# A change to a kernel

A Trainium2 kernel in raw Bass. Each change is traced through the code before it is run; then its result is given, and at the end why.

## The inputs

From the reference program:

~~~python
D_MODEL = 1024
BATCH = 1
SEQ = 1024
DEPTH = 1
DEC_BATCH = 8
DEC_SEQ = 4
PAST_LEN = 2048
PAGE_SIZE = 128
HEAD_DIM = 64
RWKV_DIM = D_MODEL // 2
RWKV_HEADS = RWKV_DIM // HEAD_DIM
DECAY_RANK = 64
ICLR_RANK = 64
GATE_RANK = 128
RWKV_COLS = 3 * RWKV_DIM + DECAY_RANK + ICLR_RANK + GATE_RANK
NSA_DIM = D_MODEL // 2
NSA_HEADS = NSA_DIM // HEAD_DIM
NSA_KV_HEADS = 2
NSA_GROUP = NSA_HEADS // NSA_KV_HEADS
KV_DIM = NSA_KV_HEADS * HEAD_DIM
NSA_COLS = NSA_DIM + 6 * KV_DIM + 3 * NSA_HEADS
MERGE_COLS = 2 * D_MODEL
IN_COLS = RWKV_COLS + NSA_COLS + MERGE_COLS
CMP_LEN = 32
CMP_STRIDE = 16
CMP_HIDDEN = 2 * HEAD_DIM
SEL_BLOCK = 64
SEL_TOPK = 16
WINDOW = 512
Q_BLOCK = 128
D_FF = ((8 * D_MODEL // 3 + 127) // 128) * 128
CONV_W = 3
RMS_EPS = 1e-6
GN_EPS = 64e-5
FORCE_BONUS = 1e4
NEG_BIG = 1e9
kernel_name = 'hybrid_rwkv7_nsa_convglu_step'
~~~

The reference program's inputs, by name, type and shape:

~~~text
x_prompt: float32 [1, 1024, 1024]
x_sample: float32 [8, 4, 1024]
cache_k_cmp: float32 [1, 160, 128, 2, 64]
cache_v_cmp: float32 [1, 160, 128, 2, 64]
cache_k_sel: float32 [1, 160, 128, 2, 64]
cache_v_sel: float32 [1, 160, 128, 2, 64]
cache_k_win: float32 [1, 8, 512, 2, 64]
cache_v_win: float32 [1, 8, 512, 2, 64]
state_rwkv_shift: float32 [1, 8, 1792]
state_rwkv_wkv: float32 [1, 8, 8, 64, 64]
state_ffn_conv: float32 [1, 8, 2, 2816]
page_table: int32 [8, 16]
c_prompt: float32 [1, 1024]
c_sample: float32 [8, 1024]
w_ada: float32 [1, 1024, 6144]
b_ada: float32 [1, 6144]
norm_mix: float32 [1, 1024]
norm_ffn: float32 [1, 1024]
w_in: float32 [1, 1024, 5144]
rwkv_mu: float32 [1, 1792]
rwkv_w0: float32 [1, 512]
rwkv_w2: float32 [1, 64, 512]
rwkv_a0: float32 [1, 512]
rwkv_a2: float32 [1, 64, 512]
rwkv_g2: float32 [1, 128, 512]
rwkv_kk: float32 [1, 512]
rwkv_ka: float32 [1, 512]
rwkv_rk: float32 [1, 8, 64]
rwkv_lnw: float32 [1, 512]
rwkv_lnb: float32 [1, 512]
nsa_qn: float32 [1, 64]
nsa_kcn: float32 [1, 64]
nsa_ksn: float32 [1, 64]
nsa_kwn: float32 [1, 64]
cmp_k_w1: float32 [1, 32, 64, 128]
cmp_k_pe: float32 [1, 32, 64]
cmp_k_w2: float32 [1, 128, 64]
cmp_v_w1: float32 [1, 32, 64, 128]
cmp_v_pe: float32 [1, 32, 64]
cmp_v_w2: float32 [1, 128, 64]
w_pa: float32 [1, 512, 1024]
w_pb: float32 [1, 512, 1024]
w_o: float32 [1, 1024, 1024]
ffn_w_up: float32 [1, 1024, 5632]
ffn_conv_w: float32 [1, 3, 2816]
ffn_conv_b: float32 [1, 2816]
ffn_w_down: float32 [1, 2816, 1024]
~~~

## The kernel

This version passes the check below. Parts that the changes do not touch are left out, as marked.

~~~python
from contextlib import ExitStack
import numpy as np
import concourse.bass as bass
from concourse import mybir
ALU = mybir.AluOpType
ACT = mybir.ActivationFunctionType
F32 = mybir.dt.float32
F32R = mybir.dt.float32r
I32 = mybir.dt.int32
AX = mybir.AxisListType.X
D = 1024
SEQ = 1024
# ... lines 13 to 50 left out
def shape_constants():
# ... lines 52 to 73 left out
    lhs = np.zeros((128, 128))
    lhs[32], lhs[33] = 1.0, -(p % 4)
# ... lines 76 to 107 left out
    row = ((p % 64)[:, None] // 4 == np.arange(8)[None]) * 1.0
# ... lines 109 to 125 left out
def split(nc, engine, source, hi, lo, done, count):
    engine.tensor_copy(hi, source).then_inc(done, 1)
    engine.wait_ge(done, count + 1)
    engine.tensor_tensor(lo, source, hi.bitcast(F32), ALU.subtract).then_inc(done, 1)
# ... lines 130 to 137 left out
        mm = nc.tensor.matmul(out[at:at + 32, :], S["cT"][:, k, :], wa[:, k, :], start=(k < 4), stop=(k >= 4))
# ... lines 139 to 155 left out
def norm_in(nc, A, S, main):
    with ExitStack() as ctx:
# ... lines 158 to 184 left out
        with nc.Block() as block:
# ... lines 186 to 255 left out
            def _(pool):
                for k in range(KC):
                    pool.wait_ge(w_hi, k + 1)
                    nc.gpsimd.tensor_tensor(S["wn"][1][:, k, :], wn[k % 3], S["wn"][0][:, k, :].bitcast(F32),
                                            ALU.subtract).then_inc(w_lo, 1)
            @block.vector
            def _(dve):
# ... lines 263 to 294 left out
                def h_low(i):
                    dve.wait_ge(S["h_hi"], i + 1)
                    nc.vector.tensor_tensor(HP[1][:, i % 2, :, :], S["hT"][:, :, 128 * i:128 * i + 128], HP[0][:, i % 2, :, :].bitcast(F32),
                                            ALU.subtract).then_inc(S["h_lo"], 1)
# ... lines 299 to 365 left out
def project_nsa(nc, A, S, main, O, gate_dram):
    with ExitStack() as ctx:
        sb = lambda n, s: ctx.enter_context(nc.sbuf_tensor(n, s, F32))
        ps = lambda n, s: ctx.enter_context(nc.psum_tensor(n, s, F32))
# ... lines 370 to 395 left out
        with nc.Block() as block:
            @block.sync
            def _(sp):
# ... lines 399 to 415 left out
                for i, (t0, n) in enumerate(TILES):
# ... lines 417 to 423 left out
                    if i == 8:
# ... lines 425 to 428 left out
                        for kind in range(2):
                            src = (O["kc"], O["vc"])[kind][0].rearrange("(m r) c -> m r c", r=16)
                            for g in range(2):
                                dst = raw_prompt(S, kind)[:, 1024 * g:1024 * g + 1024]
# ... lines 433 to 436 left out
                    for (op, os), c in outs:
                        dst = op[t0:t0 + n, :] if i < 8 else os[:, :]
                        sp.dma_start(dst, P[0:n, i % 2, c:c + 128]).then_inc(out_done[i % 2], 16)
# ... lines 440 to 542 left out
            def _(dve):
# ... lines 544 to 552 left out
                def h_rest(i):
                    t0, n = TILES[i]
                    dve.wait_ge(h_hi, i + 1)
                    nc.vector.tensor_tensor(HP[1][:, i % 2, :, 0:n], S["hT"][:, :, t0:t0 + n],
                                            HP[0][:, i % 2, :, 0:n].bitcast(F32), ALU.subtract).then_inc(h_lo, 1)
                for i, (t0, n) in enumerate(TILES):
# ... lines 559 to 591 left out
                    elif m >= 0:
                        at = 4 * (m % 2)
                        part = S[sets[m]][1][:, at:at + 4, :]
# ... lines 595 to 610 left out
def load_pages(nc, sp, S, pool, page, dst, done):
    row = sp.value_load(S["table"][0:1, page:page + 1], min_val=0, max_val=POOL - 1)
    sp.dma_start(dst, pool[bass.ds(row, 1), :, :].rearrange("a p n -> p (a n)")).then_inc(done, 16)
# ... lines 614 to 619 left out
def compress(nc, A, S, main, O):
    with ExitStack() as ctx:
        sb = lambda n, s: ctx.enter_context(nc.sbuf_tensor(n, s, F32))
        ps = lambda n, s: ctx.enter_context(nc.psum_tensor(n, s, F32))
        stage = ctx.enter_context(StageSemaphores(nc))
        sem = lambda n: main.enter_context(nc.semaphore(n))
        X, pe_col = S["cx"], S["cpe"]
# ... lines 627 to 639 left out
        U = sb("cu", [128, 2, 2, 256])
# ... lines 641 to 647 left out
        pX = ps("pX", [128, 2, 8, 64])
# ... lines 649 to 674 left out
        with nc.Block() as block:
# ... lines 676 to 856 left out
            def _(dve):
# ... lines 858 to 867 left out
                for kind in range(2):
                    for g in range(2):
                        dve.wait_ge(xp_t, 2 * kind + g + 1)
                        nc.vector.tensor_copy(turned_prompt(S, kind)[:, g, :, 0:64], pX[:, g]).then_inc(xp_done, 1)
# ... lines 872 to 913 left out
                def weights_low(kind):
                    dve.wait_ge(w_high, kind + 1)
                    dve.wait_ge(conv, kind + 1)
                    nc.vector.tensor_tensor(w1_lo[kind][:, :, :], w1[kind][:, :, :], w1_hi[kind][:, :, :].bitcast(F32),
                                            ALU.subtract).then_inc(w_low, 1)
                def pages_low(m):
# ... lines 920 to 922 left out
                    for g in range(2):
                        dve.wait_ge(x_high, 2 * m + g + 1)
                        nc.vector.tensor_tensor(by_step(low_of(slot, kind, half), g), by_step(rows_of(slot, kind, half), g),
                                                high_of(m, g).bitcast(F32), ALU.subtract).then_inc(x_low, 1)
# ... lines 927 to 943 left out
def attend_prompt(nc, A, S, main, O):
    with ExitStack() as ctx:
        sb = lambda n, s: ctx.enter_context(nc.sbuf_tensor(n, s, F32))
        ps = lambda n, s: ctx.enter_context(nc.psum_tensor(n, s, F32))
# ... lines 948 to 950 left out
        SEL, WINB, CMP = 0, 1, 2
# ... lines 952 to 962 left out
        r3 = pages[0:64, 14336:14336 + NBLK * NBLK].rearrange("p (a b) -> p a b", b=NBLK)
        rows = [slice(32 * s, 32 * s + 32) for s in range(4)]
        pS, pT, pO = ps("ps_p", [128, 4, 512]), ps("pt_psum_p", [128, 3, 512]), ps("po_p", [128, 512])
        tab, ready, scored, shifted, biased, probs, turned, valued, inverted, scaled, folded, queried, chain = (
            sem(f"ap_{n}") for n in ("tab", "ready", "scored", "shifted", "biased", "probs", "turned", "valued", "inverted", "scaled", "folded",
                                     "queried", "chain"))
        out = [sem(f"ap_out{n}") for n in range(3)]
        s_neg, s_probs, s_weighed, s_ranked = (sem(f"ap_sample_{n}") for n in ("neg", "probs", "weighed", "ranked"))
        steps = [(i, br) for i in range(7, -1, -1) for br in (CMP, WINB, SEL)]
        NS = len(steps)
        slope = lambda h: 2.0 ** -(h + 1)
        def extent(n):
            i, br = steps[n]
            if br == CMP:
                return 0, NCMP_P
            first = 0 if br == SEL else max(0, i - 4)
            return first, (i + 1 - first) * 128
        def held(n):
            i, br = steps[n]
            if br == CMP:
                return probs_c
            nk = extent(n)[1]
            at = 0 if br == WINB else 1024 * min(5, i + 1)
            return pages[:, at:at + 8 * nk].rearrange("p (h n) -> p h n", h=8)
        blocks = lambda n: -(-extent(n)[1] // 128)
        pieces = lambda n: -(-extent(n)[1] // 512)
        def keys(n, g):
            i, br = steps[n]
            half = slice(64 * g, 64 * g + 64)
            first, nk = extent(n)
            if br == CMP:
                return S["ckT"][half, 8, 0:NCMP_P]
            return (S["ksT"], S["kwT"])[br][half, first * 128:first * 128 + nk]
        def values(n, g, b):
            i, br = steps[n]
            half = slice(64 * g, 64 * g + 64)
            if br == CMP:
                return S["cv"][0:NCMP_P, 8, half]
            return (S["vs"], S["vw"])[br][:, extent(n)[0] + b, half]
        def table(n):
            i, br = steps[n]
            nk = extent(n)[1]
            if br == CMP:
# ... lines 1006 to 1008 left out
        sample_events = {1: ("begin",), 2: ("gates",), 3: ("scores",), 4: ("exp",), 5: ("factor", "weigh"), 6: ("turn", "sums"),
                         7: ("score", "equal"), 8: ("values", "lower", "count"), 9: ("greater", "more"), 10: ("rank",), 11: ("rows",)}
        order = []
        for s in range(NS + 2):
            scores = [[("score", s, j, c, g) for g in range(2)] for j in range(4) for c in range(pieces(s))] if s < NS else []
            prob = [[("exp", s - 1, h)] for h in range(8)] if 1 <= s <= NS else []
            value = []
            if s >= 2:
                n = s - 2
                nb = blocks(n)
                for b in range(nb + 2):
                    value.append([("turn", n, b, g) for g in range(2)] if b < nb else [])
                    if b >= 2:
                        value[-1].append(("value", n, b - 2))
                if steps[n][1] == SEL:
                    value.append([("fold", n)])
            if prob:
                for pair in range(3):
                    prob[2 * pair + 2].append(("invert", s - 1, pair))
                prob.append([("invert", s - 1, 3)])
            sample = [[("sample", x)] for x in sample_events.get(s, ())]
            lanes = [x for x in (scores, prob, value, sample) if x]
            place = lambda x, k: (0.85 if x is prob else 0.8 if x is value else 1.0) * (k + 0.5) / len(x) + (0.2 if x is value else 0.0)
# ... lines 1032 to 1036 left out
        kinds_of = {"score": [("score",), ("sample", "scores"), ("sample", "values")], "exp": [("exp",)], "turn": [("turn",)],
                    "ring": [("turn",)] + [("sample", x) for x in ("gates", "turn", "sums", "rows")], "value": [("value",)]}
        for name, kinds in kinds_of.items():
            nth[name] = {e: n for n, e in enumerate(e for e in order if e[:1] in kinds or e in kinds)}
        score_at, prob_at, turn_at, ring_at, value_at = (nth[k] for k in ("score", "exp", "turn", "ring", "value"))
        last_turn = lambda n: ring_at[("turn", n, blocks(n) - 1, 1)] + 1
        by_act = lambda e: ring_at[e] % 3 < 2
        free = {3: steps.index((7, SEL)), 2: steps.index((4, SEL)), 1: steps.index((2, SEL))}
        last_value = lambda n: value_at[("value", n, blocks(n) - 1)] + 1
        def load_slot(engine, arrived, b, some):
            for q in some:
                load_pages(nc, engine, S, A["pool_kv"], b * PAGES + q, S["kv"][slot(b)][:, q, :], S[arrived][slot(b)])
        win_copy = main.enter_context(nc.semaphore("win_copy"))
        with nc.Block() as block:
            @block.sync
            def _(sp):
                sp.dma_start(dist[:, :], A["c_attp"]).then_inc(tab, 16)
                sp.dma_start(S["c_atts"][:, :], A["c_atts"]).then_inc(S["atts_in"], 16)
                for new, old in (("kw", "win_k"), ("vw", "win_v")):
                    sp.dma_start(O[new][1][:, 0:WIN - DS, :], A[old][:, DS:WIN, :]).then_inc(win_copy, 16)
                for b in (3, 2, 1):
                    sp.wait_ge(turned, last_turn(free[b]))
                    if b == 3:
                        sp.wait_ge(s_ranked, 1)
                    load_slot(sp, "kv_sp", b, range(PAGES))
                    if b == 2:
                        sp.wait_ge(valued, last_value(free[2]))
                        for w in (1, 3):
                            sp.dma_start(S["kw"][w], A["win_kT"][w]).then_inc(S["kw_in"][w], 16)
                sp.wait_ge(queried, 1)
                sp.wait_ge(scored, len(score_at))
                load_slot(sp, "kv_sp", 0, range(0, PAGES, 2))
                sp.wait_ge(win_copy, 32)
            @block.gpsimd
            def _(pool):
                for h in range(8):
                    nc.gpsimd.memset(slopes[:, h:h + 1], -slope(h)).then_inc(ready, 1)
                for e in order:
                    if e == ("exp", free[2] + 3, 0):
                        pool.wait_ge(valued, last_value(free[2]))
                        for w in (1, 3):
                            pool.dma_start(S["vw_rows"][w], A["win_v"][w].rearrange("(c p) d -> p c d", p=128)).then_inc(S["vw_in"][w], 16)
                    if e[0] == "exp":
                        _, n, h = e
                        i, br = steps[n]
                        x = held(n)[:, h, 0:extent(n)[1]]
                        gate = 3 * h + (1, 2, 0)[br]
                        pool.wait_ge(inverted, 4 * n + h // 2 + 1)
# ... lines 1085 to 1087 left out
            def _(pe):
# ... lines 1089 to 1138 left out
                for e in order:
# ... lines 1140 to 1142 left out
                    elif e[0] == "score":
                        _, _, j, c, g = e
                        i, br = steps[n]
# ... lines 1146 to 1151 left out
                    elif e[0] == "turn":
                        _, _, b, g = e
                        t = ring(e)
                        pe.wait_ge(scaled, prob_at[("exp", n, 4 * g + 3)] + 1)
# ... lines 1156 to 1160 left out
                    elif e[0] == "value":
# ... lines 1162 to 1164 left out
                        br = steps[n][1]
                        if b == 0 and br == CMP and turn >= 1:
                            pe.wait_ge(folded, turn)
                        for g in range(2):
                            r = ring_at[("turn", n, b, g)]
                            pe.wait_ge(out[r % 3], r // 3 + 1)
                            mm = nc.tensor.matmul(pO[64 * g:64 * g + 64, :], values(n, g, b),
                                                  PT[0:w, turn_at[("turn", n, b, g)] % 6, :], start=(br == CMP and b == 0),
                                                  stop=(br == SEL and b == blocks(n) - 1))
                        mm.then_inc(valued, 1)
            @block.scalar
            def _(act):
                def sample(e):
                    if e[1] == "exp":
                        act.wait_ge(s_neg, 1)
                        for gg in range(2):
                            nc.scalar.activation(Pc[:, gg, :], Pc[:, gg, :], ACT.Exp, bias=neg[:, gg:gg + 1], scale=C["slope"],
# ... lines 1182 to 1187 left out
                for e in order:
# ... lines 1189 to 1191 left out
                    elif e[0] == "exp":
# ... lines 1193 to 1199 left out
                    elif e[0] == "turn" and by_act(e):
# ... lines 1201 to 1203 left out
                        if t >= 6:
                            act.wait_ge(valued, (t - 6) // 2 + 1)
                        nc.scalar.activation(PT[0:w, t % 6, :], pT[0:w, r % 3, :], ACT.Copy).then_inc(out[r % 3], 1)
            @block.vector
            def _(dve):
# ... lines 1209 to 1214 left out
                for g in range(2):
                    half = slice(64 * g, 64 * g + 64)
                    dst = S["qblk"][half, :, 16 * g:16 * g + 16].rearrange("p b (j t) -> p j b t", t=4)
                    for j in range(4):
                        last = nc.vector.tensor_copy(dst[:, j], S["qT"][half, j, SEQ:T].rearrange("p (b t) -> p b t", t=4))
# ... lines 1220 to 1289 left out
                for e in order:
# ... lines 1291 to 1294 left out
                    i, br = steps[n]
# ... lines 1296 to 1315 left out
                    elif e[0] == "invert":
                        part = sums[:, n % 4, 2 * e[2]:2 * e[2] + 2]
                        dve.wait_ge(probs, prob_at[("exp", n, 2 * e[2] + 1)] + 1)
                        link(nc.vector.tensor_scalar(part, part, 1e-30, None, ALU.max))
                        nc.vector.reciprocal(part, part).then_inc(inverted, 1)
                    elif e[0] == "turn" and not by_act(e):
# ... lines 1322 to 1324 left out
                        if t >= 6:
                            dve.wait_ge(valued, (t - 6) // 2 + 1)
                        nc.vector.tensor_copy(PT[0:w, t % 6, :], pT[0:w, r % 3, :]).then_inc(out[r % 3], 1)
                    elif e[0] == "fold":
                        dve.wait_ge(valued, last_value(n))
                        nc.vector.tensor_copy(S["ybT"][:, :, i * 128:i * 128 + 128],
                                              pO[:, :].rearrange("p (j q) -> p j q", j=4)).then_inc(folded, 1)
def attend_samples(nc, A, S, main):
    with ExitStack() as ctx:
        sb = lambda n, s: ctx.enter_context(nc.sbuf_tensor(n, s, F32))
        ps = lambda n, s: ctx.enter_context(nc.psum_tensor(n, s, F32))
# ... lines 1336 to 1346 left out
        scored, neg_ok, probs, turned, valued, merged, chain = (
            sem(f"as_{n}") for n in ("scored", "neg", "probs", "turned", "valued", "merged", "chain"))
# ... lines 1349 to 1353 left out
        late_in = {(part, queue): main.enter_context(nc.semaphore(f"late_{part}_{queue}"))
                   for part, by in (("k", keys_by), ("v", rows_by)) for queue in by}
        def late_part(eng, queue, part, b):
            half = slice(0, 128) if part == "k" else slice(128, 256)
            for q in (keys_by if part == "k" else rows_by)[queue]:
# ... lines 1359 to 1361 left out
                eng.dma_start(KV[slot(b)][:, q, half], source).then_inc(late_in[part, queue], 16)
# ... lines 1363 to 1370 left out
        for br, gg in UNITS:
# ... lines 1372 to 1377 left out
        with nc.Block() as block:
            @block.sync
            def _(sp):
# ... lines 1381 to 1389 left out
                for part in "kv":
                    sp.wait_ge(*((scored, scores_at["sel", 0] - 3) if part == "k" else (valued, at["sel", 0] + 1)))
# ... lines 1392 to 1394 left out
            def _(pool):
# ... lines 1396 to 1403 left out
                pool.wait_ge(valued, at["win", 0] + 1)
                for b in range(4, NB):
                    window(b)
                for part in "kv":
                    pool.wait_ge(*((scored, scores_at["sel", 0] - 3) if part == "k" else (valued, at["sel", 0] + 1)))
# ... lines 1409 to 1411 left out
            def _(pe):
# ... lines 1413 to 1458 left out
                def values(br, gg):
# ... lines 1460 to 1479 left out
                    mm.then_inc(valued, 1)
# ... lines 1481 to 1511 left out
            def _(act):
# ... lines 1513 to 1524 left out
                def evict(br, gg):
                    for c in range(len(BATCH[br])):
                        e = ("turn", br, gg, c)
                        if by_act(e):
                            r = spot[e]
                            act.wait_ge(turned, r + 1)
                            if gg:
                                act.wait_ge(valued, at[br, 0] + 1)
# ... lines 1533 to 1535 left out
                def output(gg):
                    r = spot[("out", gg)]
                    act.wait_ge(turned, r + 1)
                    for g in range(2):
                        dst = S["ybT"][64 * g:64 * g + 64, :, SEQ + 16 * gg:SEQ + 16 * gg + 16]
                        dst = dst.rearrange("p j (s t) -> p j s t", t=4)
# ... lines 1542 to 1562 left out
            def _(dve):
# ... lines 1564 to 1591 left out
                def merge_unit(br, gg):
                    u = at[br, gg]
                    dve.wait_ge(valued, u + 1)
# ... lines 1595 to 1598 left out
                def evict(br, gg):
                    for c in range(len(BATCH[br])):
                        e = ("turn", br, gg, c)
                        if not by_act(e):
                            r = spot[e]
                            dve.wait_ge(turned, r + 1)
                            if gg:
                                dve.wait_ge(valued, at[br, 0] + 1)
# ... lines 1607 to 1625 left out
def weight_ring(nc, S, main):
    S["w_raw"] = S["ring"].enter_context(nc.sbuf_tensor("w_raw", [128, 2, 1024], F32, side="right"))
# ... lines 1628 to 1630 left out
def load_block(sp, S, n, source):
# ... lines 1632 to 1634 left out
    dst = S["w_raw"][:, n % 2, 0:rows * width].rearrange("p (k n) -> p k n", n=width)
    sp.dma_start(dst, source).then_inc(S["w_in"][n % 2], 16)
def split_block(nc, pool, S, n, size=1024):
# ... lines 1638 to 1741 left out
        mm = nc.tensor.matmul(out[0:n, 2 * i:2 * i + 2], squares[:, t0:t0 + n], S["headsum"][:, 0:128:64], start=True, stop=True)
# ... lines 1743 to 1751 left out
def rwkv_pairs(nc, A, S, R, slots, KR, BK, V, O):
    with ExitStack() as ctx:
# ... lines 1754 to 1780 left out
        with nc.Block() as block:
# ... lines 1782 to 1807 left out
            def _(pe):
# ... lines 1809 to 1823 left out
                def across(lhs, rhs):
                    for i in range(3):
                        mm = nc.tensor.matmul(pA[:, i, 0:PIECE], lhs, rhs[:, i * PIECE:(i + 1) * PIECE], start=True, stop=True)
# ... lines 1827 to 1914 left out
            def _(dve):
# ... lines 1916 to 1923 left out
                def mix_head(n, dst):
                    dve.wait_ge(head_old, n + 1)
                    rwkv_mixed(nc, R, dst, out_of(n), n, slice(0, 2)).then_inc(head_mix, 1)
                def mix_tail(n, dst):
                    dve.wait_ge(tail_old, n + 1)
                    rwkv_mixed(nc, R, dst, out_of(n), n, slice(2, 3)).then_inc(tail_mix, 1)
                    dve.wait_ge(head_mix, n + 1)
                    dve.wait_ge(tail_mix, n + 1)
                def mix(n, dst):
                    mix_head(n, dst)
                    mix_tail(n, dst)
# ... lines 1935 to 1943 left out
                for i in range(3):
                    for q in range(KC):
                        dve.wait_ge(hi_ready, KC * i + q + 1)
                        nc.vector.tensor_tensor(h_lo[:, q, span(i)], hT[:, q, span(i)], h_hi[:, q, span(i)].bitcast(F32),
                                                ALU.subtract).then_inc(h_split, 1)
                    if i == 0:
                        dve.wait_ge(first_high, 1)
                        nc.vector.tensor_tensor(S["w_lo"][:, 0, :], S["w_raw"][:, 0, :], S["w_hi"][:, 0, :].bitcast(F32),
                                                ALU.subtract).then_inc(S["w_split"], 2)
# ... lines 1953 to 2001 left out
def rwkv_chunks(nc, R, S, sets, RB, BKT, QV, GH, O, loads_of):
    with ExitStack() as ctx:
# ... lines 2004 to 2006 left out
        U, AT, L, Y, X, XT = (slot(i) for i in (2, 3, 4, 5, 6, 7))
        spare = S["w_raw"][:, :, :].rearrange("p a n -> p (a n)")
        MT, RH = (spare[:, 1024 * k:1024 * k + 1024].rearrange("p (c t) -> p c t", t=64) for k in range(2))
        KTB = RB[:, 0:2, :].rearrange("p s n -> p (s n)").rearrange("p (c w) -> p c w", w=128)
        Sn = RB[:, 8, 0:512].rearrange("p (b c) -> p b c", b=NB)
        ktm = RB[:, 8, 512:768].rearrange("p (b t) -> p b t", t=32)
        rts = RB[:, 8, 768:832]
        Zm = ctx.enter_context(nc.sbuf_tensor("zm", [128, NB, 128], F32))
        hr = [slice(0, 64), slice(64, 128)]
        early, late = [slice(0, 32), slice(64, 96)], [slice(32, 64), slice(96, 128)]
        a_mm, a_out, masked_, y_mm, y_out, x_mm, x_out, chain = (
            sem(f"rc_{n}") for n in ("amm", "aout", "masked", "ymm", "yout", "xmm", "xout", "chain"))
        f_mm, f_out = [sem("rc_fmm0"), sem("rc_fmm1")], [sem("rc_fout0"), sem("rc_fout1")]
        pq_mm, pa_out, pd_out, u_mm, u_out, o_mm, o_out, sa_mm, zm_ok, us_mm, ys_ok, sn_read, sn_ok, ktm_ok = (
            sem(f"rc_{n}") for n in ("pqmm", "paout", "pdout", "umm", "uout", "omm", "oout", "samm", "zm", "usmm", "ys", "snread",
                                     "sn", "ktm"))
        LAST = len(PAIR_ORDER) - 1
        def arrived(n):
            return R["pair_in"][(n - 1) % 2], 16 * sum(len(loads_of(m)) for m in range((n - 1) % 2, n, 2))
        groups = [range(0, 8), range(8, 16), range(16, 17)]
        sl = [slice(0, 8), slice(8, 16), slice(16, 17)]
# ... lines 2028 to 2031 left out
        pX = [cols(2, 0, 8), cols(3, 0, 8), cols(4, 0, 1)]
        pXT = [cols(0, 0, 8), cols(1, 0, 8), cols(4, 1, 1)]
        steps = [(0, 0), (0, 1), (0, 2), (1, 0), (1, 2), (1, 1)] + [(lv, g) for lv in range(2, 6) for g in range(2)]
        x_at = {s: n + 1 for n, s in enumerate(steps)}
        y_at = {s: n + 1 for n, s in enumerate([(1, 0), (1, 1), (1, 2)] + [(lv, g) for lv in range(2, 6) for g in range(2)])}
        mask_at = {(lv + 1, g): n + 1 for n, (lv, g) in enumerate(s for s in steps if s != (1, 2) and s[0] < 5)}
# ... lines 2038 to 2042 left out
        class Pair:
# ... lines 2044 to 2048 left out
            def x_at(self, s):
                return len(steps) * self.n + x_at[s]
            def x_product(self, s):
                return (len(steps) - 3) * self.n + x_at[s] - 3
# ... lines 2053 to 2069 left out
        with nc.Block() as block:
            @block.sync
            def _(sp):
# ... lines 2073 to 2076 left out
                for P in pairs:
# ... lines 2078 to 2080 left out
                    for dst, source in loads_of(P.n):
                        sp.dma_start(dst, source).then_inc(R["pair_in"][P.n % 2], 16)
# ... lines 2083 to 2092 left out
            def _(pe):
                def advance(P, c):
# ... lines 2095 to 2101 left out
                    for h in range(2):
                        mm = nc.tensor.matmul(o[hr[h], :], MT[hr[h], c, :], U[hr[h], c, :], start=True, stop=True)
                    mm.then_inc(u_mm, 1)
                def output(P, c):
# ... lines 2106 to 2112 left out
                    for h in range(2):
                        mm = nc.tensor.matmul(o[hr[h], :], U[hr[h], c, :], RH[hr[h], c, :], start=True, stop=True)
                    if c in (7, 15) or (c == 11 and P.n == LAST):
                        mm.then_inc(o_mm, 1)
                for P in pairs:
                    Q = pairs[P.n - 1] if P.n else None
                    def each(g, dst, lhs, rhs):
                        for c in groups[g]:
                            for h in range(2):
                                mm = nc.tensor.matmul(dst[hr[h], c - 8 * g, :], lhs(hr[h], c), rhs(hr[h], c), start=True, stop=True)
                        return mm
# ... lines 2124 to 2130 left out
                    def turn_k(g):
                        b = open_fill("kt", g)
                        close_fill(each(g, cols(b, 0, 8), lambda r, c: P.KR[r, c, 0, :], lambda r, c: R["id64"][r, :]), "kt", g)
                    def gram(q):
                        banks = [open_fill("g", q, h) for h in range(2)]
                        for c in range(4 * q, min(4 * q + 4, NCH)):
                            for h in range(2):
                                o = 128 * (c - 4 * q)
                                mm = nc.tensor.matmul(pB[:, banks[h], o:o + 128], P.BK[hr[h], c].rearrange("p w t -> p (w t)"),
                                                      P.KR[hr[h], c].rearrange("p w t -> p (w t)"), start=True, stop=True)
# ... lines 2141 to 2156 left out
                    def from_values(g):
# ... lines 2158 to 2161 left out
                        for c in groups[g]:
                            for h in range(2):
                                mm = nc.tensor.matmul(o[hr[h], c - 8 * g, :], GH[64:128, c, h, 0:64], QV[64:128, c, h, :],
                                                      start=True, stop=True)
                        close_fill(mm, "bv", g)
                    def pq(j):
# ... lines 2168 to 2170 left out
                        if j == 1:
                            pe.wait_ge(x_out, P.x_at((5, 1)))
                        if j % 2 == 0:
                            pe.wait_ge(x_out, P.x_at((5, j // 2)))
# ... lines 2175 to 2177 left out
                        for c in range(4 * j, 4 * j + 4):
                            for h in range(2):
                                o = (c % 4) * 128
                                mm = nc.tensor.matmul(pB[0:64, b + h, o:o + 128], XT[hr[h], c, :], KTB[hr[h], c, :],
                                                      start=True, stop=True)
                        mm.then_inc(pq_mm, 1)
                    def transition(g):
# ... lines 2185 to 2189 left out
                        for c in groups[g]:
                            for h in range(2):
                                mm = nc.tensor.matmul(o[hr[h], c - 8 * g, :], GH[0:64, c, h, 0:64], BKT[0:64, c, hr[h]],
                                                      start=True, stop=True)
                        close_fill(mm, "mt", g)
                    def reader(g):
# ... lines 2196 to 2198 left out
                        for c in groups[g]:
                            for h in range(2):
                                mm = nc.tensor.matmul(o[hr[h], c - 8 * g, :], GH[0:64, c, h, 0:64], GH[0:64, c, h, 64:128],
                                                      start=True, stop=True)
                        close_fill(mm, "rh", g)
                    def sources(g):
# ... lines 2205 to 2208 left out
                        for c in groups[g]:
                            for h in range(2):
                                mm = nc.tensor.matmul(o[hr[h], c - 8 * g, :], BKT[:, c, hr[h]], QV[:, c, h, :], start=True, stop=True)
                        close_fill(mm, "n", g)
                    def inside(g):
                        b = open_fill("yf", g)
                        o = cols(b, 0, 8)
                        for c in groups[g]:
                            for h in range(2):
                                mm = nc.tensor.matmul(o[hr[h], c - 8 * g, :], QV[:, c, h, :], GH[:, c, h, 64:128], start=True, stop=True)
# ... lines 2219 to 2221 left out
                    each(0, pAT[0], lambda r, c: P.BK[r, c, 0, :], lambda r, c: P.KR[r, c, 0, :])
                    if Q:
                        pe.wait_ge(ys_ok, P.n)
                    each(0, pAN[0], lambda r, c: P.KR[r, c, 0, :], lambda r, c: P.BK[r, c, 0, :]).then_inc(a_mm, 1)
# ... lines 2226 to 2228 left out
                    each(1, pAT[1], lambda r, c: P.BK[r, c, 0, :], lambda r, c: P.KR[r, c, 0, :])
                    each(1, pAN[1], lambda r, c: P.KR[r, c, 0, :], lambda r, c: P.BK[r, c, 0, :]).then_inc(a_mm, 1)
                    if Q:
                        advance(Q, 8)
                    each(2, pAT[2], lambda r, c: P.BK[r, c, 0, :], lambda r, c: P.KR[r, c, 0, :])
                    each(2, pAN[2], lambda r, c: P.KR[r, c, 0, :], lambda r, c: P.BK[r, c, 0, :]).then_inc(a_mm, 1)
# ... lines 2235 to 2238 left out
                    def product(lv, g):
                        pe.wait_ge(masked_, P.mask_at((lv, g)))
                        if lv == 1:
                            pe.wait_ge(a_out, 3 * P.n + g + 1)
                        pe.wait_ge(x_out, P.x_at((lv - 1, g)))
                        if lv == 5:
                            for c in groups[g]:
                                for h in range(2):
                                    mm = nc.tensor.matmul(pY[g][late[h], c - 8 * g, 0:32], L[early[h], c, 32:64], X[early[h], c, 0:32],
# ... lines 2248 to 2250 left out
                        each(g, pY[g], lambda r, c: L[r, c, :], lambda r, c: X[r, c, :]).then_inc(y_mm, 1)
                    def correction(lv, g):
                        pe.wait_ge(y_out, P.y_at((lv, g)))
                        if lv == 5:
                            for c in groups[g]:
                                for h in range(2):
                                    mm = nc.tensor.matmul(pXT[g][early[h], c - 8 * g, 32:64], Y[late[h], c, 0:32], XT[late[h], c, 32:64],
                                                          start=True, stop=True)
                            mm.then_inc(x_mm, 1)
                            return
                        each(g, pX[g], lambda r, c: XT[r, c, :], lambda r, c: Y[r, c, :])
                        each(g, pXT[g], lambda r, c: Y[r, c, :], lambda r, c: XT[r, c, :]).then_inc(x_mm, 1)
                    product(1, 0)
                    product(1, 1)
                    product(1, 2)
                    gram(0)
                    if Q:
                        advance(Q, 10)
                    pe.wait_ge(y_out, P.y_at((1, 2)))
                    correction(1, 0)
# ... lines 2271 to 2273 left out
                    pe.wait_ge(x_out, P.x_at((1, 2)))
# ... lines 2275 to 2326 left out
                    for h in range(2):
                        for q in range(NB):
                            mm = nc.tensor.matmul(pB[64 * h:64 * h + 32, b, 0:64], ktm[hr[h], q, :], P.sT[hr[h], q, :],
# ... lines 2330 to 2341 left out
                    for h in range(2):
                        mm = nc.tensor.matmul(pB[0:64, 3 - h, 0:64], XT[hr[h], 16, :], rts[hr[h], :], start=True, stop=True)
# ... lines 2344 to 2353 left out
                    for h in range(2):
                        mm = nc.tensor.matmul(pB[hr[h], 1, :].rearrange("p (b v) -> p b v", b=NB), BKT[:, 16, hr[h]], Zm[:, :, hr[h]],
                                              start=True, stop=True)
                    mm.then_inc(us_mm, 1)
                    for h in range(2):
                        nc.tensor.matmul(pB[hr[h], 2, 128:160], QV[:, 16, h, :], GH[:, 16, h, 64:96], start=True, stop=False)
                    advance(P, 6)
                    for h in range(2):
                        for q in range(NB):
                            mm = nc.tensor.matmul(pB[hr[h], 2, 128 + 4 * q:132 + 4 * q], P.sT[hr[h], q, :],
                                                  P.KR[hr[h], 16, 1, 4 * q:4 * q + 4], start=False, stop=(q == NB - 1))
# ... lines 2365 to 2378 left out
            def _(act):
                for P in pairs:
                    def entries(g):
                        act.wait_ge(a_mm, 3 * P.n + g + 1)
                        nc.scalar.activation(AT[:, sl[g], :], pAT[g], ACT.Copy).then_inc(a_out, 1)
                    def product(lv, g):
                        act.wait_ge(y_mm, P.y_at((lv, g)))
                        if lv == 5:
                            nc.scalar.activation(Y[late[0], sl[g], 0:32], pY[g][late[0], :, 0:32], ACT.Copy)
                            nc.scalar.activation(Y[late[1], sl[g], 0:32], pY[g][late[1], :, 0:32], ACT.Copy).then_inc(y_out, 1)
                            return
                        nc.scalar.activation(Y[:, sl[g], :], pY[g], ACT.Copy).then_inc(y_out, 1)
                    def half_table(kind, g, o):
                        act.wait_ge(*P.filled(kind, g))
                        n = len(groups[g])
                        nc.scalar.activation(KTB[:, sl[g], o:o + 64], cols(P.bank(kind, g), 0, n),
# ... lines 2395 to 2456 left out
            def _(dve):
# ... lines 2458 to 2475 left out
                for P in pairs:
                    Q = pairs[P.n - 1] if P.n else None
                    def mask(lv, g):
                        n = len(groups[g])
                        nc.vector.tensor_tensor(L[:, sl[g], :], AT[:, sl[g], :],
                                                R["lev"][:, 64 * lv:64 * lv + 64].unsqueeze(1).broadcast_to([128, n, 64]),
                                                ALU.mult).then_inc(masked_, 1)
                    def first(g):
                        n = len(groups[g])
# ... lines 2485 to 2488 left out
                        nc.vector.tensor_tensor(X[:, sl[g], :], pAN[g], table(R["lev0t"]), ALU.mult)
                        dve.wait_ge(a_out, 3 * P.n + g + 1)
                        link(nc.vector.tensor_tensor(XT[:, sl[g], :], AT[:, sl[g], :], table(R["lev"][:, 0:64]), ALU.mult))
                        nc.vector.tensor_tensor(X[:, sl[g], :], table(R["id64"]), X[:, sl[g], :], ALU.subtract)
                        nc.vector.tensor_tensor(XT[:, sl[g], :], table(R["id64"]), XT[:, sl[g], :], ALU.subtract).then_inc(x_out, 1)
                        mask(1, g)
                    def correction(lv, g):
                        dve.wait_ge(x_mm, P.x_product((lv, g)))
                        dve.wait_ge(x_out, P.x_at((lv, g)) - 1)
                        if lv == 5:
                            for h in range(2):
                                part = XT[early[h], sl[g], 32:64]
                                last = nc.vector.tensor_tensor(part, part, pXT[g][early[h], :, 32:64], ALU.subtract)
                            last.then_inc(x_out, 1)
                            return
                        nc.vector.tensor_tensor(X[:, sl[g], :], X[:, sl[g], :], pX[g], ALU.subtract)
                        nc.vector.tensor_tensor(XT[:, sl[g], :], XT[:, sl[g], :], pXT[g], ALU.subtract).then_inc(x_out, 1)
                        if (lv + 1, g) in mask_at:
                            mask(lv + 1, g)
                    def gram(q):
                        n = min(4, NCH - 4 * q)
                        for h in range(2):
                            dve.wait_ge(*P.filled("g", q, h))
                            nc.vector.tensor_tensor(GH[:, 4 * q:4 * q + n, h, :],
# ... lines 2513 to 2521 left out
                    def transition(g):
                        dve.wait_ge(*P.filled("mt", g))
                        nc.vector.tensor_tensor(MT[:, sl[g], :], cols(P.bank("mt", g), 0, 8),
                                                R["id64"].unsqueeze(1).broadcast_to([128, 8, 64]),
                                                ALU.add).then_inc(P.emptied("mt", g)[0], 1)
                    def reader(g):
                        dve.wait_ge(*P.filled("rh", g))
                        nc.vector.tensor_tensor(RH[:, sl[g], :], cols(P.bank("rh", g), 0, 8), P.KR[:, sl[g], 1, :],
                                                ALU.add).then_inc(P.emptied("rh", g)[0], 1)
                    def sources(g):
                        dve.wait_ge(*P.filled("n", g))
                        nc.vector.tensor_tensor(U[:, 8 * g + 1:8 * g + 9, :], cols(P.bank("n", g), 0, 8),
                                                P.W1[:, sl[g]].unsqueeze(2).broadcast_to([128, 8, 64]),
# ... lines 2535 to 2587 left out
                    nc.vector.scalar_tensor_tensor(rts[0:32], pB[0:32, b, 0:64], -1.0, KTB[0:32, 16, 64:128], ALU.mult, ALU.subtract)
                    nc.vector.scalar_tensor_tensor(rts[64:96], pB[64:96, b, 0:64], -1.0, KTB[64:96, 16, 64:128], ALU.mult,
                                                   ALU.subtract).then_inc(P.emptied("rs", 0)[0], 1)
# ... lines 2591 to 2625 left out
def merge(nc, A, S, R, main, O):
    with ExitStack() as ctx:
# ... lines 2628 to 2651 left out
        with nc.Block() as block:
# ... lines 2653 to 2673 left out
            def _(pool):
                split_block(nc, pool, S, M0)
                for i in range(3):
                    pool.wait_ge(y_ready, i + 1)
                    nc.gpsimd.tensor_tensor(y_lo[:, i], S["ybT"][:, :, span(i)], y_hi[:, i].bitcast(F32),
                                            ALU.subtract).then_inc(y_split, 1)
# ... lines 2680 to 2795 left out
            def _(dve):
# ... lines 2797 to 2817 left out
                def h_rest(i, qs):
                    for q in qs:
                        dve.wait_ge(hi_ready, KC * i + q + 1)
                        nc.vector.tensor_tensor(h_lo[:, q, span(i)], hT[:, q, span(i)], h_hi[:, q, span(i)].bitcast(F32),
                                                ALU.subtract).then_inc(h_split, 1)
# ... lines 2823 to 2831 left out
                for ph in range(16):
# ... lines 2833 to 2838 left out
                    for i in range(3):
# ... lines 2840 to 2844 left out
                        dst = hT[:, f, span(i)] if first else tb[:, :]
                        nc.vector.tensor_tensor(dst, pY[:, k % 2, 0:PIECE], sg[:, span(i)], ALU.mult).then_inc(used, 1)
# ... lines 2847 to 2849 left out
                        if ph == 7:
                            dve.wait_ge(y_ready, 3 + i + 1)
                            nc.vector.tensor_tensor(y_lo[:, i], S["yaT"][:, :, span(i)], y_hi[:, i].bitcast(F32),
                                                    ALU.subtract).then_inc(y_split, 1)
                        elif ph == 15 and i == 0:
                            for q in range(KC - 1):
                                dve.wait_ge(hi_ready, 3 * KC + q + 1)
                                nc.vector.tensor_tensor(h_lo[:, q, 0:384], hT[:, q, 0:384], h_hi[:, q, 0:384].bitcast(F32),
                                                        ALU.subtract).then_inc(h_split, 1)
def out_proj(nc, A, S, main, x2_dram, gate_dram):
    with ExitStack() as ctx:
# ... lines 2861 to 2872 left out
        m_hi, m_split, mm, gated, added, squared, rooted, inverse, normed, turned, done, hi_done, lo_done, ring_free = (
            sem(f"op_{n}") for n in ("m_hi", "m_split", "mm", "gated", "added", "squared", "rooted", "inverse", "normed", "turned",
                                     "done", "hi", "lo", "ring_free"))
# ... lines 2876 to 2879 left out
        with nc.Block() as block:
# ... lines 2881 to 2989 left out
            def _(dve):
                def mix_low(count, part):
                    dve.wait_ge(m_hi, count)
                    nc.vector.tensor_tensor(h_lo[part], mT[part], h_hi[part].bitcast(F32), ALU.subtract).then_inc(m_split, 1)
# ... lines 2994 to 3018 left out
                def low(j):
                    t0, n = TILES[j]
                    dve.wait_ge(hi_done, j + 1)
                    nc.vector.tensor_tensor(h_lo[:, :, t0:t0 + n], mT[:, :, t0:t0 + n], h_hi[:, :, t0:t0 + n].bitcast(F32),
                                            ALU.subtract).then_inc(lo_done, 1)
# ... lines 3024 to 3067 left out
        mm = S["up_mm"] = sem("fu_mm")
# ... lines 3069 to 3144 left out
def ffn_down(nc, A, S, main, aT, x2_dram, gate_dram, y):
    with ExitStack() as ctx:
# ... lines 3147 to 3161 left out
        first_hi, first_lo, gate_in, hi_done, lo_done, mm, evicted, turned, gated, added = (
            sem(f"fd_{n}") for n in ("first_hi", "first_lo", "gate_in", "hi", "lo", "mm", "evicted", "turned", "gated", "added"))
# ... lines 3164 to 3171 left out
        with nc.Block() as block:
# ... lines 3173 to 3262 left out
            def _(dve):
# ... lines 3264 to 3278 left out
                for f in range(4):
                    dve.wait_ge(*((first_hi, f + 1) if f < 3 else (hi_done, 1)))
                    nc.vector.tensor_tensor(AR[1][:, 0, f, :], aT[:, f, 0:PIECE], AR[0][:, 0, f, :].bitcast(F32),
                                            ALU.subtract).then_inc(first_lo if f < 3 else lo_done, 1)
                for m, (n, i) in enumerate(pieces[1:], 1):
# ... lines 3284 to 3289 left out
                    nc.vector.tensor_tensor(AR[1][:, m % 3, 0:b - a, :], aT[:, a:b, PIECE * i:PIECE * i + PIECE],
                                            AR[0][:, m % 3, 0:b - a, :].bitcast(F32), ALU.subtract).then_inc(lo_done, 1)
# ... lines 3292 to 3295 left out
        def sb(name, shape, ctx=main):
            return ctx.enter_context(nc.sbuf_tensor(name, shape, F32))
        S = {"wkv_out": [main.enter_context(nc.semaphore(f"wkv_out{p}")) for p in range(4)]}
# ... lines 3299 to 3349 left out
                S["kv_ring"] = sb("kv_ring", [128, 4, PAGES, 256], nsa)
# ... lines 3351 to 3385 left out
    I = {n: _np.asarray(a) for n, a in inputs.items()}
# ... lines 3387 to 3461 left out
~~~

## The check

Each version is built for the chip and then run in the instruction-level simulator with its race detector on. The run must end, and the outputs must be finite and agree with the reference within bounds. A version can fail by a data race, a semaphore race, a deadlock, NaN or inf, wrong values, a read of memory that it has not written, or a refusal by the build. The simulator fills memory that was never written with NaN and refuses most reads of bytes that still belong to an earlier tile. The race detector takes semaphore waits and drains, with what follows from them, as order. Queue order serves between TensorE's matmuls and transposes, except in the row-tile case below; on another engine it does not order a compute instruction's write after an earlier compute instruction's read, whatever the distance. It also counts as data races, when nothing orders them, two engines on one PSUM bank and 32-partition quadrant, reads included; two matmuls from different row tiles of one tiling mode into one bank and quadrant; and two Pool instructions in which different Q7 cores both read or both write the same 16 partitions, the cores being counted from each operand's start partition. A wait on an engine's compute instruction covers its earlier compute instructions. Most reads of SBUF or PSUM bytes last written under another tensor's name are refused, padding included.

## Change 1, to the kernel above

~~~diff
--- before.py
+++ after.py
@@ -968,7 +968,7 @@
                                      "queried", "chain"))
         out = [sem(f"ap_out{n}") for n in range(3)]
         s_neg, s_probs, s_weighed, s_ranked = (sem(f"ap_sample_{n}") for n in ("neg", "probs", "weighed", "ranked"))
-        steps = [(i, br) for i in range(7, -1, -1) for br in (CMP, WINB, SEL)]
+        steps = [(i, br) for i in range(7, -1, -1) for br in (CMP, SEL, WINB)]
         NS = len(steps)
         slope = lambda h: 2.0 ** -(h + 1)
         def extent(n):
@@ -1020,7 +1020,7 @@
                     value.append([("turn", n, b, g) for g in range(2)] if b < nb else [])
                     if b >= 2:
                         value[-1].append(("value", n, b - 2))
-                if steps[n][1] == SEL:
+                if steps[n][1] == WINB:
                     value.append([("fold", n)])
             if prob:
                 for pair in range(3):
@@ -1042,6 +1042,7 @@
         last_turn = lambda n: ring_at[("turn", n, blocks(n) - 1, 1)] + 1
         by_act = lambda e: ring_at[e] % 3 < 2
         free = {3: steps.index((7, SEL)), 2: steps.index((4, SEL)), 1: steps.index((2, SEL))}
+        halves_free = steps.index((4, WINB))
         last_value = lambda n: value_at[("value", n, blocks(n) - 1)] + 1
         def load_slot(engine, arrived, b, some):
             for q in some:
@@ -1060,7 +1061,7 @@
                         sp.wait_ge(s_ranked, 1)
                     load_slot(sp, "kv_sp", b, range(PAGES))
                     if b == 2:
-                        sp.wait_ge(valued, last_value(free[2]))
+                        sp.wait_ge(valued, last_value(halves_free))
                         for w in (1, 3):
                             sp.dma_start(S["kw"][w], A["win_kT"][w]).then_inc(S["kw_in"][w], 16)
                 sp.wait_ge(queried, 1)
@@ -1072,8 +1073,8 @@
                 for h in range(8):
                     nc.gpsimd.memset(slopes[:, h:h + 1], -slope(h)).then_inc(ready, 1)
                 for e in order:
-                    if e == ("exp", free[2] + 3, 0):
-                        pool.wait_ge(valued, last_value(free[2]))
+                    if e == ("exp", halves_free + 3, 0):
+                        pool.wait_ge(valued, last_value(halves_free))
                         for w in (1, 3):
                             pool.dma_start(S["vw_rows"][w], A["win_v"][w].rearrange("(c p) d -> p c d", p=128)).then_inc(S["vw_in"][w], 16)
                     if e[0] == "exp":
@@ -1170,7 +1171,7 @@
                             pe.wait_ge(out[r % 3], r // 3 + 1)
                             mm = nc.tensor.matmul(pO[64 * g:64 * g + 64, :], values(n, g, b),
                                                   PT[0:w, turn_at[("turn", n, b, g)] % 6, :], start=(br == CMP and b == 0),
-                                                  stop=(br == SEL and b == blocks(n) - 1))
+                                                  stop=(br == WINB and b == blocks(n) - 1))
                         mm.then_inc(valued, 1)
             @block.scalar
             def _(act):
~~~

### Trace

1. The diff, hunk by hunk.
 - `steps`: the branch order per query block goes from CMP, WINB, SEL to CMP, SEL, WINB. This touches every table built from `steps`, the columns of `pages` that `held` picks, and the indices in `order`.
 - `value.append([("fold", n)])`: now after WINB. It touches `pO`, `folded`, `ybT`.
 - `halves_free`: a new name, the index of (4, WINB).
 - SP wait before the `S["kw"][w]` loads: `valued` at `last_value(halves_free)`.
 - Pool wait before the `vw_rows` loads: the same value, placed at `("exp", halves_free + 3, 0)`.
 - matmul `stop`: now on WINB's last block.

2. Indices. `i` runs 7 to 0, three steps each. Step 0 is (7,CMP), 1 is (7,SEL), 2 is (7,WINB). (4,SEL) is 10 and (4,WINB) is 11. (3,CMP) is 12, (3,SEL) 13, (3,WINB) 14. The last steps are (0,CMP) 21, (0,SEL) 22, (0,WINB) 23. `halves_free` is 11.

3. Does the accumulation in `pO` still open and close correctly? `start=(br == CMP and b == 0)` opens it at the block's first step, and CMP is still first. `stop` is on WINB, now the last. The values of the three steps come in order n, n+1, n+2, so SEL accumulates between them. `fold` waits `dve.wait_ge(valued, last_value(n))` with n the WINB step, which is the last of the three. The next block's CMP waits `pe.wait_ge(folded, turn)`. One fold per block remains, so the count holds. Closed.

4. Do the keyed lookups follow the branch? `keys`, `values`, `table`, `extent` and `gate = 3 * h + (1, 2, 0)[br]` all test `br`, never a position within the three. Closed by those lines.

5. Are the window halves reloaded too early? The loads of `S["kw"][w]` and `vw_rows` replaced a wait on (4,SEL), which used to follow (4,WINB). Now (4,WINB) is the later one, and both queues wait for its last value. For i = 3 the window starts at `max(0, 3 - 4)` = 0 and spans blocks 0 to 3, while i = 4 spans 0 to 4. Waiting for step 11 thus gives at least the same cover for the i = 4 window as before. The Pool trigger `("exp", 14, 0)` is in `order`, since 14 < 24, and step 11's values (stage 13) precede step 14's exp (stage 15) in the plan. The layout of those halves is left out. Nothing printed contradicts this placement.

6. Space in `pages`. From `at = 0 if br == WINB else 1024 * min(5, i + 1)` and length 8*nk, in fp32 columns:
 - WINB 7 to 4: nk = 640, columns 0 to 5120. WINB 3: 0 to 4096. WINB 2: 0 to 3072. WINB 1: 0 to 2048. WINB 0: 0 to 1024.
 - SEL 7: 5120 to 13312. SEL 6: 5120 to 12288. SEL 5: 5120 to 11264. SEL 4: 5120 to 10240. SEL 3: 4096 to 8192. SEL 2: 3072 to 6144. SEL 1: 2048 to 4096. SEL 0: 1024 to 2048.
 Within one block SEL and WINB are disjoint in either order: SEL i starts at or above the end of WINB i.

7. Which tenants meet across blocks? In the old order SEL i was followed two steps later by WINB i-1. SEL 4 started at 5120 with WINB 3 ending at 4096, and SEL 3 started at 4096 with WINB 2 ending at 3072. Those were disjoint. WINB i and SEL i-1 were four steps apart. In the new order WINB i and SEL i-1 are two steps apart. First trips: WINB 7 ends at 5120 and SEL 6 starts at 5120, disjoint; WINB 6 with SEL 5 and WINB 5 with SEL 4 also meet at 5120. Middle trip: WINB 4 (step 11) holds 0 to 5120 and SEL 3 (step 13) holds 4096 to 8192. They share 4096 to 5120. Then WINB 3 with SEL 2 shares 3072 to 4096, WINB 2 with SEL 1 shares 2048 to 3072, and WINB 1 with SEL 0 shares 1024 to 2048.

8. Are steps n and n+2 alive together? In the plan for s, `scores` belongs to step s, `prob` to s-1 and `value` to s-2. At s = 13 the scores of SEL 3 are made while `("turn", 11, b, g)` is still transposing WINB 4's scaled probabilities, which live in `held(11)`. Heads of WINB 4 are 640 columns wide: head 6 is 3840 to 4480, head 7 is 4480 to 5120. SEL 3's heads are 512 wide: head 0 is 4096 to 4608, head 1 is 4608 to 5120. So heads 0 and 1 of SEL 3 fall on heads 6 and 7 of WINB 4, which every `("turn", 11, b, 1)` still reads.

9. Does placement in `order` separate them? `place` puts score group k at (k+0.5)/len. For i = 3, `pieces` is 1, so four groups land near 0.125, 0.375, 0.625, 0.875. The value lane of step 11 has seven entries, nb = 5 plus 2, at 0.8*(k+0.5)/7 + 0.2, about 0.26 to 0.94. The first score groups come before most of the turns. Order on different queues would not settle it anyway.

10. Could an unprinted wait before the `held` write close it? The lines that move scores into `held` (within 1296 to 1315) are left out. The reuse the old layout required was at distance 3, such as WINB i by WINB i-1, so a wait on step n-3's turns suffices there. For step 13 that covers step 10, not 11. A wait on step n-2's last turn is ruled out by the old plan itself. `pS` has four banks, and a step with i = 7 and SEL issues 4 x 2 x 2 = 16 score matmuls, so PE must have banks emptied during the stage. PE takes `order` in sequence, and the last turn of step s-2 lies late in that same stage. An eviction waiting for it would stop PE's later scores in front of that turn. The passing code therefore does not hold the eviction until step n-2 is turned on every step. No diff line adds a wait for the new pair.

11. Remaining places. `free[3]`, `free[2]` and `free[1]` still name the SEL steps. The last tenants above 8192 and above 4096 are SEL 4 and SEL 2, with WINB 4 (to 5120) earlier than SEL 2, so those waits still fit the computed columns if slots are 4096 wide. The definition of `slot` and slot 0's layout are left out; no finding there.

12. Forecast. The accumulation, fold and window reload follow the reorder. The column plan of `held` does not: the write of SEL 3's heads 0 and 1 meets PE's transposes, and possibly Pool's scaling, of WINB 4's heads 6 and 7 with nothing printed to order them. The detector is expected to report an unordered write against a read in `pages`. Wrong probabilities would be the secondary effect.

Verdict before the run: it fails with a data race (chance of passing: 6 in 100).

### Result

The version failed with a data race.

~~~text
RaceCondition: Single-core race (core 0)
WRITE(kv_ring) without proper synchronization with prior op READ(kv_ring) which is PE instruction #2053, but this WRITE is only synchronized with PE instructions through #2044.
Prior Instruction I-7075 :  PE Matmult out=[dt.float32@pt_psum_p_set+1408:[[1536, 128], [1, 128]]] in=[dt.float32@cst_set:[[267, 128], [1, 128]], dt.float32@kv_ring_set+4480:[[16384, 128], [1, 128]]] start_tensor_calc=True stop_tensor_calc=True is_transpose=True tile_size=(128, 128) tile_position=(0, 0)  update:S[ap_turned]++1
Current Instruction I-9172 : DVE TENSOR_TENSOR_REDUCE_ADD_MAX wait:S[ap_turned]>=94 out=[dt.float32@kv_ring_set+4096:[[16384, 128], [1, 512]], dt.float32@tops_p_set+16:[[32, 128], [1, 1]]] in=[dt.float32@ps_p_set+1024:[[2048, 128], [1, 512]], dt.float32@dist_p_set+512:[[1783, 128], [1, 512]], -300000000000000000000000000000000000000, 1] isa_opcode=174 verify=True op_name=TENSOR_TENSOR_REDUCE_ADD_MAX rd1_en=True subdim=0 shape=CustomDveShape.TTSS imm2=0.0 row=1 perf_max=0 stateful=False 
~~~

## Trying a fix

Steps 7 and 8 found it: DVE's write at 4096, 512 wide, is SEL 3's head 0; PE #2053 reads WINB 4's head 7 at 4480. The wait, 94, is step 10's last turn. SEL needs a higher base, and loads must await its new extents.

~~~diff
--- before.py
+++ after.py
@@ -983,5 +983,5 @@
                 return probs_c
             nk = extent(n)[1]
-            at = 0 if br == WINB else 1024 * min(5, i + 1)
+            at = 0 if br == WINB else 1024 * min(5, i + 2)
             return pages[:, at:at + 8 * nk].rearrange("p (h n) -> p h n", h=8)
         blocks = lambda n: -(-extent(n)[1] // 128)
@@ -1042,5 +1042,5 @@
         last_turn = lambda n: ring_at[("turn", n, blocks(n) - 1, 1)] + 1
         by_act = lambda e: ring_at[e] % 3 < 2
-        free = {3: steps.index((7, SEL)), 2: steps.index((4, SEL)), 1: steps.index((2, SEL))}
+        free = {3: steps.index((7, SEL)), 2: steps.index((3, SEL)), 1: steps.index((1, SEL))}
         halves_free = steps.index((4, WINB))
         last_value = lambda n: value_at[("value", n, blocks(n) - 1)] + 1
~~~

SEL 3 to 0 now hold 5120-9216, 4096-7168, 3072-5120 and 2048-3072, each above the preceding WINB. Reuse at distance 3 keeps the wait behind 94. SEL 3 crosses 8192 and SEL 1 crosses 4096, so the page loads wait for those steps. The slots' 4096-column places and any left-out use of free are likely but unprinted; another fault behind the first remains possible. A pass is the likelier result. Chance of passing: 82 in 100.

The patched version passed the check.

The run confirms that the new `at` and the two later `free` steps pass together (the patched version was not run on a chip); neither hunk was tested alone. It cures the fault and keeps the reorder. It gives up overlap: the page loads of b = 2 and 1 wait three steps longer, and the `S["kw"][w]` loads queue behind b = 2. Where the slots lie is a guess at left-out lines.

## Why change 1 failed

At step 13 the message shows the write into `held(n)` waiting for the last turn of step n-3 and for no later turn. The line with that wait is left out, so the same distance at the other steps is inferred. With such a wait, tenants one or two steps apart must be disjoint. Before the change the column plan gave that.

A chip would likely be harmed (not run): `order` places SEL 3's first scores before most of step 11's turns, and the Trainium skill (Architecture) calls unsynchronised access to the same memory a real hazard.

The trace in hindsight. The forecast was right. Step 7 decided it, with step 8.

Step 9 is false in "seven entries": step 11 is a WINB step, so the diff's `fold` makes eight, from 0.25 to 0.95; its conclusion stands.

Step 10 is false in "the last turn of step s-2 lies late in that same stage" for its SEL example: in the old order step s-2 is then CMP, one block, with its turn at about 0.33 of the stage. A WINB stage after a SEL would have served.

Step 10 also inferred left-out waits; the wait in the message bears that inference out. Step 11's fit of `free` holds for the old columns; the patched version moves SEL 3 and SEL 1 up and so had to move two of its entries.

To carry over. When a change reorders the steps that share one scratch buffer, recompute each step's column range and the distance between overlapping tenants, and compare that distance with the one the existing reuse wait covers. When a repair moves a tenant, recheck also the loads that wait for its columns to fall free.
